# A change to a kernel

A Trainium2 kernel in raw Bass. Each change is traced through the code before it is run; then its result is given, and at the end why.

## The inputs

From the reference program:

~~~python
D_MODEL = 1024
BATCH = 1
SEQ = 1024
DEPTH = 2
N_MIXERS = 2
HEAD_DIM = 64
N_ATTN_HEADS = D_MODEL // (2 * HEAD_DIM)
ATTN_QK_DIM = 2 * N_ATTN_HEADS * HEAD_DIM
ATTN_V_DIM = N_ATTN_HEADS * 2 * HEAD_DIM
NA_HEADS = D_MODEL // HEAD_DIM
GRID_W = 64
NA_KH = 8
NA_KW = 16
D_FF = 2816
CONV_W = 3
Q_BLOCK = 128
LN_EPS = 1e-5
RMS_EPS = 1e-5
kernel_name = "hybrid_diffattn_natten_convffn_deepnorm"
_drawn_inputs = setup_inputs
def setup_inputs(seed: int = 0) -> dict:
    key = jax.random.key(seed)
    ks = jax.random.split(key, 20)
    n_a = (DEPTH + 1) // 2
    n_b = DEPTH // 2
    beta = (8.0 * DEPTH) ** -0.25
    sd = D_MODEL ** -0.5
    nrm = jax.random.normal
    x = nrm(ks[0], (BATCH, SEQ, D_MODEL), jnp.float32)
    attn_w_qk = nrm(ks[1], (n_a, D_MODEL, 2 * ATTN_QK_DIM), jnp.float32) * sd
    attn_w_v = nrm(ks[2], (n_a, D_MODEL, ATTN_V_DIM), jnp.float32) * (sd * beta)
    attn_w_qkv = jnp.concatenate([attn_w_qk, attn_w_v], axis=-1)
    attn_w_o = nrm(ks[3], (n_a, ATTN_V_DIM, D_MODEL), jnp.float32) * (ATTN_V_DIM ** -0.5 * beta)
    attn_lambda = nrm(ks[4], (n_a, 4, HEAD_DIM), jnp.float32) * 0.1
    attn_subln_g = 1.0 + 0.02 * nrm(ks[5], (n_a, 2 * HEAD_DIM), jnp.float32)
    na_dim = NA_HEADS * HEAD_DIM
    na_w_qk = nrm(ks[6], (n_b, D_MODEL, 2 * na_dim), jnp.float32) * sd
    na_w_v = nrm(ks[7], (n_b, D_MODEL, na_dim), jnp.float32) * (sd * beta)
    na_w_qkv = jnp.concatenate([na_w_qk, na_w_v], axis=-1)
    na_b_qkv = 0.01 * nrm(ks[8], (n_b, 3 * na_dim), jnp.float32)
    na_rpb = 0.05 * nrm(ks[9], (n_b, NA_HEADS, 2 * NA_KH - 1, 2 * NA_KW - 1), jnp.float32)
    na_w_o = nrm(ks[10], (n_b, na_dim, D_MODEL), jnp.float32) * (na_dim ** -0.5 * beta)
    na_b_o = 0.01 * nrm(ks[11], (n_b, D_MODEL), jnp.float32)
    ffn_w_in = nrm(ks[12], (DEPTH, D_MODEL, 2 * D_FF), jnp.float32) * (sd * beta)
    ffn_b_in = 0.01 * nrm(ks[13], (DEPTH, 2 * D_FF), jnp.float32)
    ffn_conv_w = nrm(ks[14], (DEPTH, CONV_W, 2 * D_FF), jnp.float32) * (CONV_W ** -0.5)
    ffn_conv_b = 0.01 * nrm(ks[15], (DEPTH, 2 * D_FF), jnp.float32)
    ffn_w_out = nrm(ks[16], (DEPTH, D_FF, D_MODEL), jnp.float32) * (D_FF ** -0.5 * beta)
    ffn_b_out = 0.01 * nrm(ks[17], (DEPTH, D_MODEL), jnp.float32)
    ln_g = 1.0 + 0.02 * nrm(ks[18], (DEPTH, 2, D_MODEL), jnp.float32)
    ln_b = 0.02 * nrm(ks[19], (DEPTH, 2, D_MODEL), jnp.float32)
    return {"x": x, "attn_w_qkv": attn_w_qkv, "attn_w_o": attn_w_o,
            "attn_lambda": attn_lambda, "attn_subln_g": attn_subln_g,
            "na_w_qkv": na_w_qkv, "na_b_qkv": na_b_qkv, "na_rpb": na_rpb,
            "na_w_o": na_w_o, "na_b_o": na_b_o,
            "ffn_w_in": ffn_w_in, "ffn_b_in": ffn_b_in, "ffn_conv_w": ffn_conv_w,
            "ffn_conv_b": ffn_conv_b, "ffn_w_out": ffn_w_out, "ffn_b_out": ffn_b_out,
            "ln_g": ln_g, "ln_b": ln_b}
def setup_inputs(seed=0):
    import zlib
    import numpy as np
    out = dict(_drawn_inputs(seed))
    spreads = {}
    factors = {'attn_lambda': 24.162,
     'attn_subln_g': 8.0,
     'na_b_qkv': 8.0,
     'na_rpb': 49.261,
     'na_b_o': 8.0,
     'ffn_b_in': 25.325,
     'ffn_conv_b': 26.348,
     'ffn_b_out': 5.55}
    for name, (base, spread) in spreads.items():
        noise = np.random.default_rng([zlib.crc32(name.encode()), seed]).standard_normal(out[name].shape)
        drawn = base * np.exp(spread * noise) if base else spread * noise
        out[name] = __import__('jax').numpy.asarray(drawn.astype(out[name].dtype))
    for name, factor in factors.items():
        out[name] = (out[name] * factor).astype(out[name].dtype)
    return out
~~~

## The kernel

This version passes the check below. Parts that the changes do not touch are left out, as marked.

~~~python
from contextlib import ExitStack
import concourse.bass as bass
from concourse import mybir
F32 = mybir.dt.float32
F32R = mybir.dt.float32r
ALU = mybir.AluOpType
ACT = mybir.ActivationFunctionType
P = 128
BANK = 512
LEFT = 48
def hold(eng, sem, value, passed):
    eng.wait_ge(sem, value)
    eng.sem_inc(passed, 1)
class Mem:
# ... lines 15 to 20 left out
    def sb(self, name, shape, dt=F32):
        return self.ctx.enter_context(self.nc.sbuf_tensor(f"{self.prefix}_{name}", shape, dt))
    def ps(self, name, shape):
        return self.ctx.enter_context(self.nc.psum_tensor(f"{self.prefix}_{name}", shape, F32))
# ... lines 25 to 40 left out
def diff_attention_stage(nc, x, w_qkv, lam_vec, subln_g, rpb, Z, OT, XTh, XTl, ident, S, lambda_init, shared_raw, next_tiles):
    D = w_qkv.shape[0]
    KT = D // P
    DH = 64
    H = D // P
    QT = S // P
# ... lines 47 to 59 left out
    with ExitStack() as ctx:
# ... lines 61 to 65 left out
        raw = m.sb("raw", [P, 3, S])
        QS = m.sb("QS", [P, 2, S], F32R)
        KH = m.sb("KH", [P, 2, S], F32R)
        KL = m.sb("KL", [P, 2, S], F32R)
        Vh = m.sb("Vh", [P, QT, P], F32R)
        Vl = m.sb("Vl", [P, QT, P], F32R)
# ... lines 72 to 84 left out
        lamv = m.sb("lamv", [P, 4 * DH])
        lamp = m.sb("lamp", [P, 2, DH])
# ... lines 87 to 98 left out
        pb = m.ps("pb", [P, BANK])
        xp = [Sc[t % 2][:].rearrange("p (k n) -> p k n", n=P) for t in range(QT)]
        ORDER = [0, 2, 1, 3, 4, 5]
        ident_zero, ident_ready = m.sem("ident_zero"), m.sem("ident_ready")
        x_in = [m.sem(f"x_in{t}") for t in range(QT)]
        x_turned, x_high, x_low = m.sem("x_turned"), m.sem("x_high"), m.sem("x_low")
        w_in = [m.sem(f"w_in{i}") for i in range(2)]
        w_high, w_low = m.sem("w_high"), m.sem("w_low")
        consts_in, const_set, iota_done, strip_ready = (m.sem(x) for x in ("consts_in", "const_set", "iota_done", "strip_ready"))
        lam_dots, lam_exps, lam_ready, g_ready = (m.sem(x) for x in ("lam_dots", "lam_exps", "lam_ready", "g_ready"))
        proj_done, proj_out = m.sem("proj_done"), m.sem("proj_out")
        stack_high, stack_low, kl_dup, kh_dup = (m.sem(x) for x in ("stack_high", "stack_low", "kl_dup", "kh_dup"))
        scored = [m.sem(f"scored{c}") for c in range(2)]
        biased = [m.sem(f"biased{c}") for c in range(2)]
        exped = [m.sem(f"exped{c}") for c in range(2)]
        inverted, scaled, combined = m.sem("inverted"), m.sem("scaled"), m.sem("combined")
        turned, t_high, t_low = m.sem("turned"), m.sem("t_high"), m.sem("t_low")
        pv_done, og_ready, sq_ready, sum_done, ms_ready, rms_ready, diag_ready, spread, o_ready = (
            m.sem(x) for x in ("pv_done", "og_ready", "sq_ready", "sum_done", "ms_ready", "rms_ready",
                               "diag_ready", "spread", "o_ready"))
        dve_passed, pool_passed = m.sem("dve_passed"), m.sem("pool_passed")
        o_stored = [m.sem(f"o_stored{i}") for i in range(2)]
        block = ctx.enter_context(nc.Block())
# ... lines 122 to 128 stand in the diff
            def load_x(t):
                if t >= XB:
                    sp.wait_ge(x_turned, t - XB + 1)
                sp.dma_start(xin[t], x[t * P:(t + 1) * P, :]).then_inc(x_in[t], 16)
            def load(h, j):
                if j == 2:
                    sp.wait_ge(w_low, 3 * h + 1)
                elif not (isinstance(h, int) and h == 0):
                    sp.wait_ge(w_low, 3 * h - j)
                src = w_qkv.rearrange("(k p) n -> p k n", p=P)
                sp.dma_start(wraw[:, j % 2], src[:, :, bass.ds(h * P + j * D, P)]).then_inc(w_in[j % 2], 16)
            for t in range(QT // 2):
                load_x(t)
            load(0, 0)
            load(0, 1)
            for t in range(QT // 2, QT):
                load_x(t)
            load(0, 2)
            sp.wait_ge(rows_zeroed, 1)
            sp.dma_start(rows[:, :, LEFT:LEFT + rpb.shape[2]],
                         rpb.rearrange("h r c -> (h r) c").rearrange("(a p) c -> p a c", p=NR // 2)).then_inc(rows_in, 16)
            sp.dma_start(lamv[:], lam_vec.rearrange("(o a) d -> o (a d)", o=1).to_broadcast([P, 4 * DH])).then_inc(consts_in, 16)
            sp.dma_start(gsub[:, 0:1], subln_g.rearrange("(p o) -> p o", o=1)).then_inc(consts_in, 16)
# ... lines 152 to 158 left out
            def head(h, first, load_two_on, load_three_on):
                if load_two_on:
                    load(h + 2, 0)
                if not first:
# ... lines 163 to 190 left out
        def _(pool):
# ... lines 192 to 200 left out
            def split(h, j):
# ... lines 202 to 206 left out
                nc.gpsimd.tensor_tensor(out=wl[:, j], in0=wraw[:, j % 2], in1=wh[:, j].bitcast(F32),
                                        op=ALU.subtract).then_inc(w_low, 1)
# ... lines 209 to 219 left out
            def double_k(h, before):
                hold(pool, *before, pool_passed)
                for c in range(2):
                    a, b = slice(c * DH, (c + 1) * DH), slice((1 - c) * DH, (2 - c) * DH)
                    hold(pool, stack_high, 4 * h + 2 * c + 1, pool_passed)
                    nc.gpsimd.tensor_scalar(KH[b, c], KH[a, c].bitcast(F32), 1.0, 1.0, ALU.mult, ALU.mult).then_inc(kh_dup, 1)
                    hold(pool, kh_dup, 2 * h + c + 1, pool_passed)
            def head(h, first, split_next, split_last, last=False):
                for t in range(QT):
                    if t or not first:
# ... lines 230 to 234 left out
                    if t % 2 == 0 and (t >= 4 or not first):
# ... lines 236 to 255 left out
        def _(pe):
# ... lines 257 to 268 left out
                    k, p = i // 3, i % 3
                    w, x = ((wh, XTh), (wh, XTl), (wl, XTh))[p]
                    last = nc.tensor.matmul(out[:], w[:, j // 2, k], x[:, k, t0:t0 + BANK], start=(i == 0),
                                            stop=(i == 3 * KT - 1))
                if i0 + n == 3 * KT:
                    last.then_inc(proj_done, 1)
            def score(h, qt):
                n = 8 * h + qt
                for c in range(2):
                    if not (isinstance(n, int) and n == 0):
                        pe.wait_ge(exped[c], n)
                    for half in range(NH):
                        out = Sc[c][:, half * BANK:(half + 1) * BANK]
                        q = QS[:, c, qt * P:(qt + 1) * P]
                        nc.tensor.matmul(out, q, KH[:, c, half * BANK:(half + 1) * BANK], start=True, stop=False)
                        last = nc.tensor.matmul(out, q, KL[:, c, half * BANK:(half + 1) * BANK], start=False, stop=True)
                    last.then_inc(scored[c], 1)
            def turn_map(h, qt):
                pe.wait_ge(combined, 8 * h + qt + 1)
                if not (isinstance(h, int) and h == 0 and qt == 0):
                    pe.wait_ge(t_low, t_index(h, qt))
                for k in range(QT):
                    last = nc.tensor.transpose(tb[:, k, :], E[:, qt % 2, 0, k * P:(k + 1) * P], ident[:])
# ... lines 292 to 304 stand in the diff
                    for n, (v, a) in enumerate(((Vh, ATh), (Vh, ATl), (Vl, ATh))):
                        last = nc.tensor.matmul(pb[:, 0:QW], v[:, k], a[:, q % 2, k], start=(k == 0 and n == 0),
                                                stop=(k == QT - 1 and n == 2))
                last.then_inc(pv_done, 1)
            def square_sum(i):
                pe.wait_ge(sq_ready, i + 1)
                pe.wait_ge(og_ready, i + 1)
                for j in range(2):
                    last = nc.tensor.matmul(pb[:, QW + j:QW + j + 1], sq[:, j * P:(j + 1) * P], ones[:, 0:1],
                                            start=True, stop=True)
                last.then_inc(sum_done, 1)
            def spread_rms(i):
                pe.wait_ge(diag_ready, i + 1)
                nc.tensor.matmul(pb[:, QW:2 * QW], ones[:], diag[:], start=True, stop=True).then_inc(spread, 1)
            def head(h, first, last):
                done = 0
                for t in range(QT):
                    if t:
                        score(h, t)
                    if t % 2 == 0 and (t > 2 or not first):
# ... lines 325 to 331 stand in the diff
                            project(h + 1, 0, 0, EARLY)
                        pe.wait_ge(kh_dup, 2 * h + 2)
                        pe.wait_ge(kl_dup, 2 * h + 2)
                        pe.wait_ge(stack_low, 4 * h + 4)
                        score(h, t)
                        if not last:
                            project(h + 1, 0, EARLY, CHUNKS[0] - EARLY)
                    elif not last:
                        project(h + 1, done // (3 * KT), done % (3 * KT), CHUNKS[t])
                    done += CHUNKS[t]
                    if t == 1 and not first:
                        weigh(h - 1, 3)
                    elif t in PV_STEPS and t > 1:
                        weigh(h, PV_STEPS[t])
                    if t:
                        turn_map(h, t - 1)
                    elif not first:
                        turn_map(h - 1, QT - 1)
            def turn_x(t):
                pe.wait_ge(x_in[t], 16)
                if t >= 2:
                    pe.wait_ge(x_low, t - 1)
                for k in range(KT):
# ... lines 355 to 381 left out
        def _(act):
# ... lines 383 to 385 left out
            def x_high_part(t):
                act.wait_ge(x_turned, t + 1)
                nc.scalar.activation(XTh[:, :, t * P:(t + 1) * P], xp[t], ACT.Copy).then_inc(x_high, 1)
            def w_high_part(j):
                act.wait_ge(w_in[j % 2], 16 * (j // 2 + 1))
                nc.scalar.activation(wh[:, j], wraw[:, j % 2], ACT.Copy).then_inc(w_high, 1)
            def take(h, j):
                act.wait_ge(proj_done, ORDER.index(j) + 1 if isinstance(h, int) and h == 0 else 6 * h + j + 1)
                nc.scalar.activation(raw[:, j // 2, (j % 2) * BANK:(j % 2 + 1) * BANK], bank(h, j)[:], ACT.Copy,
                                     scale=-(DH ** -0.5) if j < 2 else 1.0).then_inc(proj_out, 1)
            def take_high(i, out):
                act.wait_ge(turned, i + 1)
                nc.scalar.activation(out, tb[:], ACT.Copy).then_inc(t_high, 1)
            def take_map(h, qt):
                q = qt // 2
                if not (isinstance(h, int) and h == 0 and q < 2):
                    act.wait_ge(pv_done, 4 * h + q - 1)
                take_high(t_index(h, qt), ATh[:, q % 2, :, (qt % 2) * P:(qt % 2 + 1) * P])
            def ready_o(i):
                act.wait_ge(pv_done, i + 1)
                nc.scalar.activation(sq[:], pb[:, 0:QW], ACT.Square).then_inc(sq_ready, 1)
                nc.scalar.activation(og[:], pb[:, 0:QW], ACT.Copy, scale=gsub[:, 1:2]).then_inc(og_ready, 1)
            def stacks(h, after):
                act.wait_ge(proj_out, 6 * h + 4)
                if after:
                    act.wait_ge(scored[1], 8 * h)
                for c in range(2):
# ... lines 413 to 418 stand in the diff
                    if t in TAKE and t and not last:
# ... lines 420 to 426 stand in the diff
                    if t % 2 == 0 and (t > 2 or not first):
                        ready_o(4 * h + t // 2 - 2)
                    if t >= 2:
                        take_map(h, t - 2)
                    elif not first:
# ... lines 432 to 442 stand in the diff
                        elif not first:
# ... lines 444 to 449 stand in the diff
            w_high_part(1)
            take(0, 0)
            for t in range(QT // 2, 3 * QT // 4):
                x_high_part(t)
            w_high_part(2)
            take(0, 2)
            for t in range(3 * QT // 4, QT):
                x_high_part(t)
# ... lines 458 to 463 stand in the diff
            nc.scalar.activation(lams[:, 2:4], lams[:, 0:2], ACT.Exp).then_inc(lam_exps, 1)
            act.wait_ge(g_ready, 1)
            head(0, True, False)
            with act.Fori(1, H - 1) as h:
                head(h, False, False)
            head(H - 1, False, True)
            ready_o(4 * H - 2)
            take_map(H - 1, QT - 2)
            take_map(H - 1, QT - 1)
            ready_o(4 * H - 1)
        @block.vector
        def _(dve):
            def x_low_part(t):
                dve.wait_ge(x_high, t + 1)
                at = (slice(None), slice(None), slice(t * P, (t + 1) * P))
                nc.vector.tensor_tensor(out=XTl[at], in0=xp[t], in1=XTh[at].bitcast(F32), op=ALU.subtract).then_inc(x_low, 1)
            def w_low_part(j):
                dve.wait_ge(w_high, j + 1)
                nc.vector.tensor_tensor(out=wl[:, j], in0=wraw[:, j % 2], in1=wh[:, j].bitcast(F32),
                                        op=ALU.subtract).then_inc(w_low, 1)
            for t in range(QT // 2):
                x_low_part(t)
            w_low_part(0)
# ... lines 487 to 490 left out
            for t in range(3 * QT // 4, QT):
                x_low_part(t)
            dve.wait_ge(consts_in, 32)
            for i in range(2):
                nc.vector.tensor_tensor_reduce(out=lamp[:, i], in0=lamv[:, 2 * i * DH:(2 * i + 1) * DH],
                                               in1=lamv[:, (2 * i + 1) * DH:(2 * i + 2) * DH], scale=1.0, scalar=0.0,
                                               op0=ALU.mult, op1=ALU.add, accum_out=lams[:, i:i + 1]).then_inc(lam_dots, 1)
            nc.vector.tensor_scalar(gsub[:, 1:2], gsub[:, 0:1], 1.0 - lambda_init, None, ALU.mult).then_inc(g_ready, 1)
            def take_low(i, high, out):
                dve.wait_ge(t_high, i + 1)
                nc.vector.tensor_tensor(out=out, in0=tb[:], in1=high.bitcast(F32), op=ALU.subtract).then_inc(t_low, 1)
            def take_map(h, qt):
                at = (slice(None), (qt // 2) % 2, slice(None), slice((qt % 2) * P, (qt % 2 + 1) * P))
                take_low(t_index(h, qt), ATh[at], ATl[at])
            def combine(n, b):
                dve.wait_ge(scaled, n + 1)
                nc.vector.scalar_tensor_tensor(out=E[:, b, 0], in0=E[:, b, 0], scalar=rden[:, b, 0:1], in1=E[:, b, 1],
                                               op0=ALU.mult, op1=ALU.add).then_inc(combined, 1)
            def finish_o(h, q):
                i = 4 * h + q
                dve.wait_ge(spread, i + 1)
                if not (isinstance(i, int) and i < 2):
                    dve.wait_ge(o_stored[q % 2], 16 * (2 * h + q // 2))
                nc.vector.tensor_tensor(out=ostage[:, q % 2], in0=pb[:, QW:2 * QW], in1=og[:], op=ALU.mult).then_inc(o_ready, 1)
# ... lines 515 to 531 stand in the diff
                    if (t or not first) and not last:
                        combine(n - 1, (t - 1) % 2)
                    if t >= 2:
                        take_map(h, t - 2)
                    elif not first:
                        take_map(h - 1, t + QT - 2)
                    if t >= 5 and t % 2 == 1:
                        finish_o(h, (t - 5) // 2)
                    elif t % 2 == 1 and not first:
                        finish_o(h - 1, (t + 3) // 2)
                    if t == 0:
                        dve.wait_ge(strip_ready, h + 1)
                    for c in range(2):
                        hold(dve, scored[c], n + 1, dve_passed)
                        nc.vector.tensor_tensor_reduce(out=Sc[c][:], in0=Sc[c][:],
                                                       in1=strip[:, (QT - 1 - t) * P:(QT - 1 - t) * P + S], scale=1.0,
                                                       scalar=3.0e38, op0=ALU.add, op1=ALU.min,
                                                       accum_out=mn[:, t % 2, c:c + 1]).then_inc(biased[c], 1)
                    if t % 2 == 0 and (t >= 4 or not first):
# ... lines 551 to 564 stand in the diff
            head(0, True, False)
            with dve.Fori(1, H - 1) as h:
                head(h, False, False)
            head(H - 1, False, True)
            take_map(H - 1, QT - 2)
            mean_square(4 * H - 2)
            combine(QT * H - 1, 1)
            finish_o(H - 1, 2)
            take_map(H - 1, QT - 1)
            mean_square(4 * H - 1)
            finish_o(H - 1, 3)
class Norm:
    EPS = 1e-5
    def __init__(self, nc, m, X, g, b, XTh, XTl, ident, turned_psum, finished):
        self.nc, self.X, self.g, self.b = nc, X, g, b
        self.XTh, self.XTl, self.ident, self.tp, self.finished = XTh, XTl, ident, turned_psum, finished
        TT, self.D = X.shape[1:]
        self.gb = m.sb("gb", [P, 2, self.D])
        self.stats = m.sb("stats", [P, self.D // BANK, 6])
        self.mv = m.sb("mv", [P, TT, 2])
        self.ve = m.sb("ve", [P, TT])
        self.rstd = m.sb("rstd", [P, TT])
        self.power = m.sb("power", [P, 1])
# ... lines 588 to 596 left out
        self.turned = m.sem("turned")
# ... lines 598 to 615 left out
    def gain(self, dve, t):
# ... lines 617 to 619 left out
        self.nc.vector.scalar_tensor_tensor(out=x, in0=x, scalar=self.mv[:, t, 0:1], in1=self.gb[:, 0], op0=ALU.subtract,
# ... lines 621 to 634 left out
    def scale(self, act, t):
        act.wait_ge(self.gained, t + 1)
        act.wait_ge(self.rooted, t + 1)
        self.nc.scalar.activation(self.X[:, t], self.X[:, t], ACT.Copy, scale=self.rstd[:, t:t + 1]).then_inc(self.scaled, 1)
# ... lines 639 to 641 left out
    def turn(self, pe, t):
# ... lines 643 to 647 left out
        last.then_inc(self.turned, 1)
    def high(self, act, t):
        act.wait_ge(self.turned, t + 1)
        self.nc.scalar.activation(self.XTh[:, :, t * P:(t + 1) * P], self.tp[t % 2][:], ACT.Copy).then_inc(self.high_done, 1)
    def low(self, dve, t):
        dve.wait_ge(self.high_done, t + 1)
        at = (slice(None), slice(None), slice(t * P, (t + 1) * P))
        self.nc.vector.tensor_tensor(out=self.XTl[at], in0=self.tp[t % 2][:], in1=self.XTh[at].bitcast(F32),
                                     op=ALU.subtract).then_inc(self.low_done, 1)
def output_stage(nc, name, OT, w_o, b_o, x, g, b, X, XTh, XTl, ident, alpha, raw, wh, wl, next_tiles):
    S, D = x.shape
    KT, TT = D // P, S // P
    with ExitStack() as ctx:
        m = Mem(nc, ctx, name)
        prefetch = Prefetch(m, raw, next_tiles)
# ... lines 663 to 681 left out
        def _(sp):
            for k in range(KT):
                if k >= 2:
                    sp.wait_ge(w_low, k - 1)
                    sp.wait_ge(o_low, k - 1)
                    sp.dma_start(raw[:, k % 2], w_o[k * P:(k + 1) * P, :]).then_inc(w_in[k % 2], 16)
# ... lines 688 to 696 left out
        def _(pool):
            norm.set_power(pool)
            for k in range(KT):
                pool.wait_ge(w_high, k + 1)
                nc.gpsimd.tensor_tensor(out=wl[:, k], in0=raw[:, k % 2], in1=wh[:, k].bitcast(F32),
                                        op=ALU.subtract).then_inc(w_low, 1)
# ... lines 703 to 718 left out
            for k in range(2):
                nc.gpsimd.tensor_scalar(wh[:, k], raw[:, k], 1.0, 1.0, ALU.mult, ALU.mult).then_inc(w_high, 1)
                pool.wait_ge(w_high, KT + k + 1)
                nc.gpsimd.tensor_tensor(out=wl[:, k], in0=raw[:, k], in1=wh[:, k].bitcast(F32),
                                        op=ALU.subtract).then_inc(w_low, 1)
# ... lines 724 to 747 left out
        def _(act):
            if b_o is not None:
                act.dma_start(bias[:], b_o.rearrange("(o d) -> o d", o=1).to_broadcast([P, D])).then_inc(bias_in, 16)
            for k in range(KT):
                if k >= 2:
                    act.wait_ge(w_in[k % 2], 16 * (k // 2))
                nc.scalar.activation(wh[:, k], raw[:, k % 2], ACT.Copy).then_inc(w_high, 1)
                act.wait_ge(o_in[k % 2], 16 * (k // 2 + 1))
                nc.scalar.activation(XTh[:, k], oraw[:, k % 2], ACT.Copy).then_inc(o_high, 1)
# ... lines 757 to 765 left out
        def _(dve):
            for k in range(KT):
                dve.wait_ge(o_high, k + 1)
                nc.vector.tensor_tensor(out=XTl[:, k], in0=oraw[:, k % 2], in1=XTh[:, k].bitcast(F32),
                                        op=ALU.subtract).then_inc(o_low, 1)
# ... lines 771 to 797 left out
def ffn_stage(nc, name, w_in_d, b_in, conv_w, conv_b, w_out, b_out, g, b, x_out, X, XTh, XTl, ident, alpha, last_layer,
              wraw, WH, WL, next_tiles):
    D = w_in_d.shape[0]
    FF = w_out.shape[0]
    KT, TT, FT = D // P, X.shape[1], FF // P
    S = TT * P
    G = FT // 2
    NT = 2 * FT
    with ExitStack() as ctx:
# ... lines 807 to 837 left out
        def _(sp):
# ... lines 839 to 841 left out
            def up(w, slot, f, gate, first=False):
                if not first:
# ... lines 844 to 876 left out
        def _(pool):
            nc.gpsimd.memset(H[:, :, 0:1], 0.0).then_inc(pads_set, 1)
            nc.gpsimd.memset(H[:, :, S + 1:S + 2], 0.0).then_inc(pads_set, 1)
            def split(w, uses, raw_slot, slot):
# ... lines 881 to 885 left out
                nc.gpsimd.tensor_tensor(out=wl[:, slot], in0=wraw[:, raw_slot], in1=wh[:, slot].bitcast(F32),
                                        op=ALU.subtract).then_inc(w_low, 1)
# ... lines 888 to 896 left out
            def round_(i, first):
                w = 6 * i + 4
                for j in range(6):
                    if first and j < 4:
                        add_bias(2 * j)
                        add_bias(2 * j + 1)
                    if j == 0:
                        pool.wait_ge(up_done, 4 * i + 2)
                        if not first:
# ... lines 906 to 927 left out
        def _(pe):
            def up_tile(a, parity, w, slot, first=False):
                if not (isinstance(w, int) and w < CUT):
                    pe.wait_ge(w_low, w + 1 - CUT)
                if not first:
                    pe.wait_ge(up_out, a - 1)
                out = ph[parity][:].rearrange("p k n -> p (k n)")
                for half in range(S // BANK):
                    at = slice(half * BANK, (half + 1) * BANK)
# ... lines 937 to 941 left out
            def down(i, w, slots, first):
                pe.wait_ge(w_low, w + 2 - CUT)
                pe.wait_ge(a_low, 2 * i + 2)
                for r in range(OUTS):
                    t, half = r // 2, r % 2
                    if not first or r >= 4:
# ... lines 948 to 995 left out
            def round_(i, first):
# ... lines 997 to 1000 left out
                down(i, w + 2, (0, 1), first)
# ... lines 1002 to 1011 left out
        def _(act):
            nc.scalar.preload_act_table(ACT.Gelu)
            act.wait_ge(par_turned, 1)
            nc.scalar.activation(par[:].rearrange("p c n -> p (c n)"), po[0][:, 0:5 * NT], ACT.Copy).then_inc(par_set, 1)
            act.wait_ge(par_set, 1)
            act.wait_ge(pads_set, 2)
            for t in range(TT):
                nc.scalar.activation(X[:, t], X[:, t], ACT.Copy, scale=alpha).then_inc(rescaled, 1)
            act.wait_ge(centre_step, 2)
            def take(f, parity, idx, first=False):
                a = 2 * f + parity
                act.wait_ge(up_done, a + 1)
                if not first:
# ... lines 1025 to 1027 left out
                if parity == 0 and not first:
# ... lines 1029 to 1035 left out
            def high(f, slot):
                act.wait_ge(prod_ready, f + 1)
                nc.scalar.activation(Ah[:, slot], C[:, 0], ACT.Copy).then_inc(a_high, 1)
            def pair(f, slot, first=False):
                take(f, 0, f, first)
                take(f, 1, f + FT, first)
# ... lines 1042 to 1063 left out
        def _(dve):
# ... lines 1065 to 1084 left out
            def pair(f, first=False, group=None):
                if not first:
# ... lines 1087 to 1094 left out
            def low(f, slot):
                dve.wait_ge(a_high, f + 1)
                nc.vector.tensor_tensor(out=Al[:, slot], in0=C[:, 0], in1=Ah[:, slot].bitcast(F32),
                                        op=ALU.subtract).then_inc(a_low, 1)
# ... lines 1099 to 1132 left out
def neighbourhood_stage(nc, w_qkv, b_qkv, Z, OT, XTh, XTl, ident, S, GW, KH_, KW, shared_raw, next_tiles):
    D = w_qkv.shape[0]
    KT = D // P
    DH = 64
    H = D // P
    ROWS = S // GW
    QT = S // P
# ... lines 1140 to 1149 left out
    lows = [start(2 * qt) for qt in range(QT)]
    wraps = [start(2 * qt + 1) != start(2 * qt) for qt in range(QT)]
    WRAP0 = wraps.index(True)
    WRAPS = sum(wraps)
    with ExitStack() as ctx:
# ... lines 1155 to 1159 left out
        raw = m.sb("raw", [P, 3, S])
        QS = m.sb("QS", [P, 2, S], F32R)
        QZ = m.sb("QZ", [P, 2, WRAPS, 2, P], F32R)
        KH = m.sb("KH", [P, 2, S], F32R)
        KL = m.sb("KL", [P, 2, S], F32R)
        V = m.sb("V", [P, QT, 2, 2, DH], F32R)
        Vx = m.sb("Vx", [P, WRAPS, 2, 2, DH], F32R)
# ... lines 1167 to 1170 left out
        otmp = m.sb("otmp", [DH, BANK])
        osum = m.sb("osum", [DH, 2, 2, P])
        ostage = m.sb("ostage", [DH, 2, BANK])
# ... lines 1174 to 1190 left out
        stack_high = [m.sem(f"stack_high{c}") for c in range(2)]
        stack_low = [m.sem(f"stack_low{c}") for c in range(2)]
        kl_dup = [m.sem(f"kl_dup{c}") for c in range(2)]
# ... lines 1194 to 1196 left out
        turned, t_high, t_low, vx_ready = m.sem("turned"), m.sem("t_high"), m.sem("t_low"), m.sem("vx_ready")
# ... lines 1198 to 1202 left out
        def t_index(h, s):
            return TURNS * h + (s if s < 2 else s + 2)
        def v_index(h, part):
            return TURNS * h + 2 + part
        def halves(c):
            return slice(c * DH, (c + 1) * DH), slice((1 - c) * DH, (2 - c) * DH)
# ... lines 1209 to 1211 left out
        def _(sp):
# ... lines 1213 to 1222 left out
            def store(h, q):
                sp.wait_ge(o_ready, 8 * h + 2 * q + 2)
                sp.dma_start(OT[bass.ds(h * P + (q // 2) * DH, DH), (q % 2) * BANK:(q % 2 + 1) * BANK],
# ... lines 1226 to 1255 left out
        def _(pool):
            def split(h, j):
# ... lines 1258 to 1262 left out
                nc.gpsimd.tensor_tensor(out=wl[:, j], in0=wraw[:, j % 2], in1=wh[:, j].bitcast(F32),
                                        op=ALU.subtract).then_inc(w_low, 1)
            tables = [0]
            def table(h, c):
# ... lines 1267 to 1269 left out
                nc.gpsimd.tensor_tensor(out=B[:, c], in0=colmask[:].unsqueeze(1).to_broadcast([P, DR, GW]), in1=B[:, c],
                                        op=ALU.subtract).then_inc(table_step, 1)
                tables[0] += 1
                pool.wait_ge(table_step, tables[0])
                for r in range(2):
                    at = slice(r * GW, (r + 1) * GW)
# ... lines 1276 to 1285 left out
            def double_k(h, c, sem, value):
                a, b = halves(c)
                pool.wait_ge(sem, value)
                pool.wait_ge(stack_high[c], 2 * h + 1)
                nc.gpsimd.tensor_scalar(KH[b, c], KH[a, c].bitcast(F32), 1.0, 1.0, ALU.mult, ALU.mult).then_inc(kh_dup[c], 1)
                pool.wait_ge(kh_dup[c], h + 1)
            def pad_q(h, c):
                pool.wait_ge(stack_high[c], 2 * h + 2)
                pool.wait_ge(stack_low[c], 2 * h + 2)
                q = QS[:, c, WRAP0 * P:(WRAP0 + WRAPS) * P].rearrange("p (t r k) -> p t r k", r=2, k=GW)
                z = QZ[:, c].rearrange("p t v (r k) -> p t (v r) k", r=2)[:, :, 0:4:3]
                nc.gpsimd.tensor_scalar(z, q.bitcast(F32), 1.0, 1.0, ALU.mult, ALU.mult).then_inc(qz_ready[c], 1)
            def cross_v(h, s):
                pool.wait_ge(t_low, v_index(h, 1) + 1)
                pool.wait_ge(scaled, STEPS * h + s + 1)
                for r in range(2):
                    at, tile = slice(r * GW, (r + 1) * GW), KB * (1 - r)
# ... lines 1303 to 1346 left out
        def _(pe):
# ... lines 1348 to 1364 left out
            def score(h, s):
                c, qt = s // QT, s % QT
                lo = lows[qt] * GW
                step = STEPS * h + s
                if s % QT == 0:
                    pe.wait_ge(stack_low[c], 2 * h + 2)
                    pe.wait_ge(kl_dup[c], h + 1)
# ... lines 1372 to 1377 left out
                q = QS[:, c, qt * P:(qt + 1) * P]
                skip = GW if wraps[qt] else 0
                nc.tensor.matmul(out[:, skip:WIDE], q, KH[:, c, lo + skip:lo + WIDE], start=True, stop=False)
                last = nc.tensor.matmul(out[:, skip:WIDE], q, KL[:, c, lo + skip:lo + WIDE], start=False, stop=True)
                if wraps[qt]:
                    for r in range(2):
                        q = QZ[:, c, qt - WRAP0, r]
                        at = lo + r * WIDE
                        nc.tensor.matmul(out[:, 0:GW], q, KH[:, c, at:at + GW], start=(r == 0), stop=False)
                        last = nc.tensor.matmul(out[:, 0:GW], q, KL[:, c, at:at + GW], start=False, stop=(r == 1))
                last.then_inc(scored, 1)
            def turn(h, s):
                i = t_index(h, s)
                pe.wait_ge(scaled, STEPS * h + s + 1)
                if i >= 2:
                    pe.wait_ge(t_low, i - 1)
                for k in range(KB):
                    last = nc.tensor.transpose(tb[i % 2][:, k, :], E[:, s % 4, k * P:(k + 1) * P], ident[:])
                last.then_inc(turned, 1)
            def turn_v(h, part):
# ... lines 1398 to 1400 left out
                pe.wait_ge(t_low, i - 1)
                for k in range(KB):
                    at = (part * KB + k) * P
                    last = nc.tensor.transpose(tb[i % 2][:, k, :], raw[:, 2, at:at + P], ident[:])
                last.then_inc(turned, 1)
            def weigh(h, s):
                c, qt = s // QT, s % QT
                step, pair = STEPS * h + s, 8 * h + s // 2
                if s == 0:
                    pe.wait_ge(t_low, v_index(h, 1) + 1)
# ... lines 1411 to 1414 left out
                pe.wait_ge(t_low, t_index(h, s) + 1)
                out = pb[pair % 2][:, (s % 2) * 2 * P:(s % 2 + 1) * 2 * P]
                p = PT[:, step % 3]
                v0 = lows[qt] * GW // P
                whole = range(1, KB) if wraps[qt] else range(KB)
                for k in whole:
                    last = nc.tensor.matmul(out, V[:, v0 + k, c].rearrange("p a d -> p (a d)"),
                                            p[:, k].rearrange("p a q -> p (a q)"), start=(k == whole[0]),
                                            stop=(k == KB - 1 and not wraps[qt]))
                if wraps[qt]:
                    for r, v in enumerate((V[:, v0, c], Vx[:, qt - WRAP0, c])):
                        at = slice(r * GW, (r + 1) * GW)
# ... lines 1427 to 1453 left out
        def _(act):
            nc.scalar.preload_act_table(ACT.Exp)
            for j in range(3):
                if j == 2:
                    act.wait_ge(w_in[0], 16)
                nc.scalar.activation(wh[:, j], wraw[:, j % 2], ACT.Copy).then_inc(w_high, 1)
            act.wait_ge(b_turned, 1)
            nc.scalar.activation(bq[:].rearrange("p j h -> p (j h)"), pb[1][:, 0:3 * H], ACT.Copy).then_inc(b_set, 1)
            act.wait_ge(b_set, 1)
            nc.scalar.activation(bq[:, 0], bq[:, 0], ACT.Copy, scale=-(DH ** -0.5)).then_inc(b_scaled, 1)
            act.wait_ge(b_scaled, 1)
            def take(h, j):
                act.wait_ge(proj_done, 6 * h + j + 1)
                nc.scalar.activation(raw[:, j // 2, (j % 2) * BANK:(j % 2 + 1) * BANK], bank(h, j)[:], ACT.Identity,
                                     bias=bq[:, j // 2, h:h + 1],
                                     scale=-(DH ** -0.5) if j < 2 else 1.0).then_inc(proj_out, 1)
            def high(h, s):
                step, i = STEPS * h + s, t_index(h, s)
                act.wait_ge(turned, i + 1)
                if step >= 3:
                    act.wait_ge(pv_done, step - 2)
                nc.scalar.activation(PT[:, step % 3, :, 0], tb[i % 2][:], ACT.Copy).then_inc(t_high, 1)
            def high_v(h, part):
                i = v_index(h, part)
                act.wait_ge(turned, i + 1)
                if h and part == 0:
                    act.wait_ge(pv_done, STEPS * h)
                nc.scalar.activation(V[:, part * KB:(part + 1) * KB, :, 0],
                                     tb[i % 2][:].rearrange("p k (c d) -> p k c d", c=2), ACT.Copy).then_inc(t_high, 1)
            def take_o(h, s):
# ... lines 1484 to 1487 left out
                nc.scalar.activation(otmp[:], pb[pair % 2][DH:P, :], ACT.Copy).then_inc(o_half, 1)
            def stacks(h, c):
                a, _ = halves(c)
                if c == 0:
                    act.wait_ge(proj_out, 6 * h + 4)
                if h:
                    act.wait_ge(scored, STEPS * h - QT * (1 - c))
                nc.scalar.activation(KH[a, c], raw[a, 1], ACT.Copy).then_inc(stack_high[c], 1)
                nc.scalar.activation(QS[a, c], raw[a, 0], ACT.Copy).then_inc(stack_high[c], 1)
            for j in range(4):
                take(0, j)
            stacks(0, 0)
            take(0, 4)
            for h in range(H):
                take(h, 5)
                for s in range(STEPS):
                    step = STEPS * h + s
                    if s in TAKE and h + 1 < H:
                        if TAKE[s] == 0:
                            act.wait_ge(stack_low[1], 2 * h + 2)
                        if TAKE[s] == 4:
                            act.wait_ge(turned, v_index(h, 1) + 1)
# ... lines 1510 to 1513 left out
                    if step >= 4:
                        act.wait_ge(turned, t_index(*back(h, s, 4)) + 1)
# ... lines 1516 to 1519 left out
                    if s == 0:
                        stacks(h, 1)
# ... lines 1522 to 1524 left out
                    if s == 11 and h + 1 < H:
                        stacks(h + 1, 0)
# ... lines 1527 to 1532 left out
        def _(dve):
            def low(h, s):
                step, i = STEPS * h + s, t_index(h, s)
                dve.wait_ge(t_high, i + 1)
                nc.vector.tensor_tensor(out=PT[:, step % 3, :, 1], in0=tb[i % 2][:],
                                        in1=PT[:, step % 3, :, 0].bitcast(F32), op=ALU.subtract).then_inc(t_low, 1)
            def low_v(h, part):
                i, at = v_index(h, part), slice(part * KB, (part + 1) * KB)
                dve.wait_ge(t_high, i + 1)
                nc.vector.tensor_tensor(out=V[:, at, :, 1], in0=tb[i % 2][:].rearrange("p k (c d) -> p k c d", c=2),
                                        in1=V[:, at, :, 0].bitcast(F32), op=ALU.subtract).then_inc(t_low, 1)
            def add_o(h, s):
# ... lines 1545 to 1548 left out
                nc.vector.tensor_tensor(out=osum[:].rearrange("p t a q -> p (t a q)"), in0=pb[i % 2][0:DH, :], in1=otmp[:],
# ... lines 1550 to 1557 left out
            def stacks(h, c):
                a, b = halves(c)
                dve.wait_ge(stack_high[c], 2 * h + 1)
                nc.vector.tensor_tensor(out=KL[a, c], in0=raw[a, 1], in1=KH[a, c].bitcast(F32),
                                        op=ALU.subtract).then_inc(stack_low[c], 1)
                dve.wait_ge(stack_high[c], 2 * h + 2)
                nc.vector.tensor_tensor(out=QS[b, c], in0=raw[a, 0], in1=QS[a, c].bitcast(F32),
                                        op=ALU.subtract).then_inc(stack_low[c], 1)
                dve.wait_ge(stack_low[c], 2 * h + 1)
                nc.vector.tensor_copy(KL[b, c], KL[a, c].bitcast(F32)).then_inc(kl_dup[c], 1)
            for j in range(3):
                dve.wait_ge(w_high, j + 1)
                nc.vector.tensor_tensor(out=wl[:, j], in0=wraw[:, j % 2], in1=wh[:, j].bitcast(F32),
                                        op=ALU.subtract).then_inc(w_low, 1)
            stacks(0, 0)
            for h in range(H):
                for s in range(STEPS):
                    c, qt = s // QT, s % QT
                    step = STEPS * h + s
                    d0 = lows[qt] - 2 * qt + 6
                    bias = BI[:, c] if wraps[qt] else B[:, c, d0:d0 + KH_]
                    if qt == 0:
# ... lines 1580 to 1594 left out
                    if s == 1:
                        stacks(h, 1)
                    if s == 12 and h + 1 < H:
                        stacks(h + 1, 0)
# ... lines 1599 to 1603 left out
def build(nc, x, attn_w_qkv, attn_w_o, attn_lambda, attn_subln_g, na_w_qkv, na_b_qkv, na_rpb, na_w_o, na_b_o,
          ffn_w_in, ffn_b_in, ffn_conv_w, ffn_conv_b, ffn_w_out, ffn_b_out, ln_g, ln_b, out):
    _, S, D = x.shape
# ... lines 1607 to 1614 left out
    with ExitStack() as ctx:
        XTh = ctx.enter_context(nc.sbuf_tensor("XTh", [P, D // P, S], F32R))
        XTl = ctx.enter_context(nc.sbuf_tensor("XTl", [P, D // P, S], F32R))
        raw = ctx.enter_context(nc.sbuf_tensor("raw_weights", [P, 2, D], F32))
# ... lines 1619 to 1622 left out
        diff_attention_stage(nc, x_dram, attn_w_qkv[0], attn_lambda[0], attn_subln_g[0], na_rpb[0], Z, OT, XTh, XTl,
                             ident, S, lambda_init, raw, first_rows[0])
        for i in range(depth):
            if i == 1:
                neighbourhood_stage(nc, na_w_qkv[0], na_b_qkv[0], Z, OT, XTh, XTl, ident, S, GW, KROWS, KCOLS, raw,
                                    first_rows[1])
            with ExitStack() as layer:
# ... lines 1630 to 1632 left out
                output_stage(nc, f"wo{i}", OT, (attn_w_o, na_w_o)[i][0], (None, na_b_o[0])[i], (x_dram, x1)[i],
                             ln_g[i, 0], ln_b[i, 0], X, XTh, XTl, ident, alpha, raw, WH, WL, first_up[i])
                ffn_stage(nc, f"ff{i}", ffn_w_in[i], ffn_b_in[i], ffn_conv_w[i], ffn_conv_b[i], ffn_w_out[i], ffn_b_out[i],
                          ln_g[i, 1], ln_b[i, 1], (x1, out_dram)[i], X, XTh, XTl, ident, alpha, i == depth - 1, raw, WH,
# ... lines 1637 to 1653 left out
~~~

## The check

Each version is built for the chip and then run in the instruction-level simulator with its race detector on. The run must end, and the outputs must be finite and agree with the reference within bounds. A version can fail by a data race, a semaphore race, a deadlock, NaN or inf, wrong values, a read of memory that it has not written, or a refusal by the build. The simulator fills memory that was never written with NaN and refuses most reads of bytes that still belong to an earlier tile. The race detector takes semaphore waits and drains, with what follows from them, as order. Queue order serves between TensorE's matmuls and transposes, except in the row-tile case below; on another engine it does not order a compute instruction's write after an earlier compute instruction's read, whatever the distance. It also counts as data races, when nothing orders them, two engines on one PSUM bank and 32-partition quadrant, reads included; two matmuls from different row tiles of one tiling mode into one bank and quadrant; and two Pool instructions in which different Q7 cores both read or both write the same 16 partitions, the cores being counted from each operand's start partition. A wait on an engine's compute instruction covers its earlier compute instructions. Most reads of SBUF or PSUM bytes last written under another tensor's name are refused, padding included.

## Change 1, to the kernel above

~~~diff
--- before.py
+++ after.py
@@ -122,7 +122,7 @@
         def bank(h, j):
             return (pa, pb)[ORDER.index(j) % 2] if isinstance(h, int) and h == 0 else pa
         def t_index(h, qt):
-            return 9 * h + (0 if qt == 0 else qt + 1)
+            return 9 * h + (qt if qt < 2 else qt + 1)
         @block.sync
         def _(sp):
             NR = rpb.shape[0] * rpb.shape[1]
@@ -292,13 +292,13 @@
                 last.then_inc(turned, 1)
             def turn_v(h):
                 pe.wait_ge(proj_out, 6 * h + 6)
-                pe.wait_ge(t_low, 9 * h + 1)
+                pe.wait_ge(t_low, 9 * h + 2)
                 for k in range(QT):
                     last = nc.tensor.transpose(tb[:, k, :], raw[:, 2, k * P:(k + 1) * P], ident[:])
                 last.then_inc(turned, 1)
             def weigh(h, q):
                 i = 4 * h + q
-                pe.wait_ge(t_low, t_index(h, 2 * q + 1) + 1)
+                pe.wait_ge(t_low, (9 * h + 2 if q == 0 else t_index(h, 2 * q + 1)) + 1)
                 if not (isinstance(i, int) and i == 0):
                     pe.wait_ge(o_ready, i)
                 for k in range(QT):
@@ -325,7 +325,7 @@
                         square_sum(4 * h + t // 2 - 2)
                     if t % 2 and (t > 3 or not first):
                         spread_rms(4 * h + t // 2 - 2)
-                    if t == 2:
+                    if t == 3:
                         turn_v(h)
                     if t == 0:
                         if not last:
@@ -413,6 +413,10 @@
                     a = slice(c * DH, (c + 1) * DH)
                     nc.scalar.activation(KH[a, c], raw[a, 1], ACT.Copy).then_inc(stack_high, 1)
                     nc.scalar.activation(QS[a, c], raw[a, 0], ACT.Copy).then_inc(stack_high, 1)
+            def double_low(h, c):
+                a, b = slice(c * DH, (c + 1) * DH), slice((1 - c) * DH, (2 - c) * DH)
+                act.wait_ge(stack_low, 4 * h + 2 * c + 1)
+                nc.scalar.activation(KL[b, c], KL[a, c].bitcast(F32), ACT.Copy).then_inc(kl_dup, 1)
             def head(h, first, last):
                 for t in range(QT):
                     n = 8 * h + t
@@ -420,7 +424,7 @@
                         if TAKE[t] == 0:
                             act.wait_ge(stack_low, 4 * h + 4)
                         if TAKE[t] == 4:
-                            act.wait_ge(turned, 9 * h + 2)
+                            act.wait_ge(turned, 9 * h + 3)
                         take(h + 1, TAKE[t])
                     if t == 0 and not first:
                         take(h, TAKE[0])
@@ -432,11 +436,13 @@
                         take_map(h - 1, t + QT - 2)
                     if t == QT - 1 and not last:
                         stacks(h + 1, True)
+                    if t == 0 and not first:
+                        double_low(h, 1)
                     for c in range(2):
-                        if t == 2 and c == 1:
+                        if t == 3 and c == 1:
                             if not first:
                                 act.wait_ge(pv_done, 4 * h)
-                            take_high(9 * h + 1, Vh[:])
+                            take_high(9 * h + 2, Vh[:])
                         act.wait_ge(biased[c], n + 1)
                         if t >= 2:
                             act.wait_ge(turned, t_index(h, t - 2) + 1)
@@ -444,6 +450,8 @@
                             act.wait_ge(turned, t_index(h - 1, t + QT - 2) + 1)
                         nc.scalar.activation(E[:, t % 2, c], Sc[c][:], ACT.Exp, scale=-1.0, bias=mn[:, t % 2, c:c + 1],
                                              accum_out=den[:, t % 2, c:c + 1]).then_inc(exped[c], 1)
+                    if t == QT - 1 and not last:
+                        double_low(h + 1, 0)
             for t in range(QT // 2):
                 x_high_part(t)
             w_high_part(0)
@@ -458,6 +466,8 @@
             for j in ORDER[2:4]:
                 take(0, j)
             stacks(0, False)
+            for c in range(2):
+                double_low(0, c)
             for j in ORDER[4:]:
                 take(0, j)
             act.wait_ge(lam_dots, 2)
@@ -515,17 +525,14 @@
             def mean_square(i):
                 dve.wait_ge(sum_done, i + 1)
                 nc.vector.tensor_scalar(ms[:], pb[:, QW:QW + 2], 1.0 / P, RMS_EPS, ALU.mult, ALU.add).then_inc(ms_ready, 1)
-            def stacks(h):
-                for c in range(2):
-                    a, b = slice(c * DH, (c + 1) * DH), slice((1 - c) * DH, (2 - c) * DH)
-                    dve.wait_ge(stack_high, 4 * h + 2 * c + 1)
-                    nc.vector.tensor_tensor(out=KL[a, c], in0=raw[a, 1], in1=KH[a, c].bitcast(F32),
-                                            op=ALU.subtract).then_inc(stack_low, 1)
-                    dve.wait_ge(stack_high, 4 * h + 2 * c + 2)
-                    nc.vector.tensor_tensor(out=QS[b, c], in0=raw[a, 0], in1=QS[a, c].bitcast(F32),
-                                            op=ALU.subtract).then_inc(stack_low, 1)
-                    dve.wait_ge(stack_low, 4 * h + 2 * c + 1)
-                    nc.vector.tensor_copy(KL[b, c], KL[a, c].bitcast(F32)).then_inc(kl_dup, 1)
+            def stacks(h, c):
+                a, b = slice(c * DH, (c + 1) * DH), slice((1 - c) * DH, (2 - c) * DH)
+                dve.wait_ge(stack_high, 4 * h + 2 * c + 1)
+                nc.vector.tensor_tensor(out=KL[a, c], in0=raw[a, 1], in1=KH[a, c].bitcast(F32),
+                                        op=ALU.subtract).then_inc(stack_low, 1)
+                dve.wait_ge(stack_high, 4 * h + 2 * c + 2)
+                nc.vector.tensor_tensor(out=QS[b, c], in0=raw[a, 0], in1=QS[a, c].bitcast(F32),
+                                        op=ALU.subtract).then_inc(stack_low, 1)
             def head(h, first, last):
                 for t in range(QT):
                     n = 8 * h + t
@@ -551,14 +558,17 @@
                         mean_square(4 * h + t // 2 - 2)
                     if last:
                         combine(n - 1, (t - 1) % 2)
-                    if t == 2:
-                        take_low(9 * h + 1, Vh[:], Vl[:])
+                    if t == 3:
+                        take_low(9 * h + 2, Vh[:], Vl[:])
                     if t == QT - 1 and not last:
-                        stacks(h + 1)
+                        stacks(h + 1, 0)
                     dve.wait_ge(exped[0], n + 1)
                     dve.wait_ge(exped[1], n + 1)
                     nc.vector.reciprocal(rden[:, t % 2], den[:, t % 2]).then_inc(inverted, 1)
-            stacks(0)
+                    if t == QT - 1 and not last:
+                        stacks(h + 1, 1)
+            for c in range(2):
+                stacks(0, c)
             dve.wait_ge(lam_exps, 1)
             nc.vector.scalar_tensor_tensor(out=neglam[:], in0=lams[:, 3:4], scalar=-lambda_init, in1=lams[:, 2:3],
                                            op0=ALU.add, op1=ALU.subtract).then_inc(lam_ready, 1)
~~~

### Trace

1. Hunks in order.
 - `t_index`: map slots in a head become 0, 1, 3..8, leaving slot 2 for V.
 - `turn_v` waits `t_low` at 9h+2. `weigh` with q == 0 waits 9h+3. PE calls `turn_v` at t == 3. All concern the transfers through tile `tb`.
 - ACT gains `double_low`, writing `KL[b, c]` and incrementing `kl_dup`.
 - ACT's wait before take 4 becomes `turned` 9h+3, and V's high part moves to t == 3 with index 9h+2.
 - ACT calls `double_low(h, 1)` at t == 0, `double_low(h + 1, 0)` at the end of t == 7, and both in the prologue.
 - DVE `stacks` is split by c and loses the `stack_low` wait and the copy. V's low part moves to t == 3. `stacks(h+1, 0)` comes before the `exped` waits and `stacks(h+1, 1)` after the reciprocal.

2. Does the numbering agree with PE issue order? PE issues `turn_map(h, 0)` at t=1 (slot 9h), `turn_map(h, 1)` at t=2 (9h+1), `turn_v` at t=3 (9h+2), then `turn_map(h, 2)` at the end of t=3 (9h+3). Map 6 at t=7 is 9h+7, and map 7 at the next t=0 is 9h+8. The next head begins at 9h+9. Every slot is used once, in order.

3. Do ACT and DVE count in that order? ACT at t=2 takes map 0; at t=3 `take_map(h, 1)` precedes the c loop, which takes V at c == 1; at t=4 comes map 2. DVE at t=3 runs `take_map(h, 1)`, then `take_low(9 * h + 2, ...)`. Both follow slots 9h, 9h+1, 9h+2, 9h+3. For the last head the tail takes maps 6 and 7, slots 9h+7 and 9h+8.

4. Is `tb` overwritten early? `turn_v` waits `t_low` 9h+2, so slots 9h and 9h+1 are fully read; DVE's low read waits for ACT's high. `turn_map(h, 2)` waits `t_low` at `t_index` = 9h+3, hence after V. For h=0 these are 2 and 3. Same-bank accesses by PE, ACT and DVE stay chained.

5. Can `turn_v` at t=3 hang? It needs DVE's `take_map(h, 1)`, which needs ACT's at t=3. PE has already issued `score(h, 3)` and `spread_rms`. Before its low, DVE does `combine(8h+2)`, fed by step-2 exps and the scaling. ACT may first do `take(h + 1, TAKE[3])`, needing a finished projection. The `TAKE` and `CHUNKS` tables are left out; `take(h, TAKE[0])` runs a step after the projection, since `project(h, ...)` lies in head h-1. No printed line makes a same-step take at t=3.

6. Can `weigh(h, 0)` hang if it sits at t=3? It needs `t_low` 9h+3. DVE's V low follows its biases, which need `score(h, 3)`, already issued, and `finish_o(h-1, 3)`, whose `spread_rms(4h-1)` was issued before `turn_v`. ACT reaches V after exp c=0, which needs `turned` 9h+2 and `biased[0]`. Then `turned` 9h+3 comes from `turn_v`. The chain ends.

7. Does `weigh(h, 0)` see all inputs? Maps 0 and 1 are slots 9h and 9h+1, V is 9h+2; `t_low` 9h+3 covers all three. For q=1 the wait is `t_index(h, 3)+1` = 9h+5, covering maps 2 and 3.

8. Are `Vh` and `Vl` overwritten while head h-1 is weighed? ACT waits `pv_done` 4h, which includes `weigh(h-1, 3)` at PE t=1. DVE's `Vl` write follows `t_high` 9h+3, hence that wait.

9. Is `raw[:, 2]` overwritten before `turn_v` reads it? Take 4 waits `turned` 9h+3, exactly V. Could that wait hang ACT by standing at t <= 3? At most one take is made per step and takes 0 to 3 come first, so take 4 cannot stand before t=5.

10. Is `double_low` reading finished data? DVE's `stack_low` order is KL c0 (4h+1), QS c0 (4h+2), KL c1 (4h+3), QS c1 (4h+4). ACT waits 4h+2c+1: 1 and 3 for h=0, 5 and 7 for h=1. Each is the needed KL write. The removed DVE wait guarded only the removed copy.

11. Is `KL[b, c]` written under PE's reads of head h-1? ACT's `stacks(h, True)` waits `scored[1]` at 8h, covering all scores of head h-1 before any `stack_high`; `double_low` follows on ACT and through `stack_low`. DVE's next write of `KL[a, c]` against ACT's read: `kl_dup` to PE, then `scored[1]`, ACT, `stack_high`, DVE. Closed.

12. Does the reader still wait? Before `score(h, 0)` PE waits `kl_dup` 2h+2 and `stack_low` 4h+4. ACT alone increments `kl_dup`, twice a head: head 0 in the prologue, head 1 at the end of head 0 and at t=0 of head 1, head H-1 likewise.

13. Head boundary, is there a cycle? At t=7 ACT `stacks(h+1, True)` needs `score(h, 7)`. DVE finishes its biases, then `stacks(h+1, 0)`; ACT exps need the biases; `double_low(h+1, 0)` needs `stacks(h+1, 0)`. DVE then gets `exped` and runs `stacks(h+1, 1)` with `stack_high` already up. At t=0 ACT takes block 5 and map 6, whose turn PE issued at t=7, then runs `double_low(h+1, 1)`. No wait there needs `score(h+1, 0)`.

14. Prologue: ACT now holds takes 4 and 5 behind DVE's `stacks(0, c)`, which follow `consts_in` 32. All `x_high_part` calls and `w_high_part(2)` precede on ACT. The SP stores behind `consts_in` need `w_low` and `rows_zeroed`; the Pool lines setting the latter are left out. No printed line ties them to takes 4 or 5.

15. Is the new activation legal? SBUF to SBUF, 64 partitions, starts 0 and 64, an fp32 view in and F32R out, as a pure copy of already rounded values. The Trainium skill's ScalarE page gives activation on SBUF operands with copy as a function. The tensor name is unchanged and no space is added.

16. Is take 0 safe against the later `stacks(h+1, 1)`? `take(h+2, 0)` waits `stack_low` 4(h+1)+4, the last raw read. `double_low` does not read raw.

17. No printed fault remains. The riskiest access is ACT's `KL[b, c]` write under the previous head's scores, closed by `act.wait_ge(scored[1], 8 * h)`; the remaining doubt is unseen Pool and `TAKE` lines. The forecast is a pass.

Verdict before the run: it passes the check (chance of passing: 88 in 100).

### Result

The version passed the check. It also gave the right result on a Trainium2 chip.

## Why change 1 passed

A near version failed with a data race:

~~~text
RaceCondition: Single-core race (core 0)
READ(da_Vh) without proper synchronization with prior op WRITE(da_Vh) which is Activation instruction #37, but this READ is only synchronized with Activation instructions through #35.
Prior Instruction I-2238 : ACT Activation wait:S[da_turned]>=3 out=[dt.float32r@da_Vh_set:[[1024, 128], [1, 1024]]] in=[dt.float32@da_tb_set:[[1024, 128], [1, 1024]], 0, 1, 0] func=ActivationFunctionType.Copy  update:S[da_t_high]++1
[cut]
~~~

From that version to this one:

~~~diff
--- before.py
+++ after.py
@@ -299,5 +299,5 @@
             def weigh(h, q):
                 i = 4 * h + q
-                pe.wait_ge(t_low, t_index(h, 2 * q + 1) + 1)
+                pe.wait_ge(t_low, (9 * h + 2 if q == 0 else t_index(h, 2 * q + 1)) + 1)
                 if not (isinstance(i, int) and i == 0):
                     pe.wait_ge(o_ready, i)
~~~

The riskiest place is the first weighing of each head. `turn_v(h)` moved from t == 2 to t == 3, so V takes slot 9h+2 and map 1, by the new `t_index`, slot 9h+1. Before the change map 1 was 9h+2 and V 9h+1, so `t_index(h, 2 * q + 1) + 1` gave 9h+3 at q == 0 and covered V. With the new numbering the same expression gives 9h+2, which covers only the two maps. `pe.wait_ge(t_low, (9 * h + 2 if q == 0 else t_index(h, 2 * q + 1)) + 1)` restores 9h+3. DVE's V low part waits `t_high` 9h+3, so that one wait covers ATh, ATl, Vh and Vl. For q >= 1 the map slots lie after V.

The near version differs only in this line. Its message names the write of `da_Vh` as instruction #37, an ACT copy from `da_tb` waiting `da_turned` >= 3: `take_high(9h + 2, Vh[:])` at h = 0. The read was synchronized only through #35. The message does not print the reader; likely it is the `weigh(0, 0)` matmul on `Vh`. The rule, that a read must be ordered after its write by waits or drains, or what follows from them, comes from the stated check and the message.

The trace in hindsight. Step 7 decided it: "`t_low` 9h+3 covers all three" is the line the near version lacks; step 17 instead ranked the `KL[b, c]` write as riskiest. Step 14 is false in "The SP stores behind `consts_in`": those are DMA loads into `lamv` and `gsub`. Steps 5, 9 and 13 rested on the left-out `TAKE` table, step 14 also on Pool lines, and step 6 on an assumed t=3 for `weigh(h, 0)`. The pass settles, for the simulator, the doubts about hangs there; the separate chip run gave the right result.

To carry over. When a transfer moves to another place in a sequence counted by one shared semaphore, recompute the wait of every consumer: a wait on a later slot may have covered the moved transfer only through the old order.
